# A change to a kernel

A Trainium2 kernel in raw Bass. Each change is traced through the code before it is run; then its result is given, and at the end why.

## The inputs

From the reference program:

~~~python
D_MODEL = 1024
BATCH = 1
SEQ = 256
DEPTH = 2
N_MIXERS = 2
N_A = (DEPTH + 1) // 2
N_B = DEPTH // 2
LRU_WIDTH = D_MODEL
N_LRU_BLOCKS = 4
LRU_BLOCK = LRU_WIDTH // N_LRU_BLOCKS
CONV_WIDTH = 4
LRU_C = 8.0
A_MIN = 0.9
A_MAX = 0.999
HEAD_DIM = 64
N_HEADS = D_MODEL // HEAD_DIM
Q_BLOCK = 128
D_FF = int(math.ceil(8 * D_MODEL / 3 / 256)) * 256
RMS_EPS = 1e-6
DEPTH_2 = 1
MOBA_HEADS = 8
MOBA_HEAD_DIM = 64
MOBA_WIDTH = MOBA_HEADS * MOBA_HEAD_DIM
MOBA_BLOCK = 256
MOBA_TOPK = 3
MOBA_QCHUNK = 128
HGRN_HEADS = 4
HGRN_KDIM = 128
HGRN_VDIM = 128
HGRN_WIDTH = HGRN_HEADS * HGRN_VDIM
HGRN_CHUNK = 64
LOG_DECAY_MASK = -1e4
EXP_CLIP = 30.0
REL_BUCKETS = 32
REL_MAX_DIST = 2048
PLE_DIM = 256
NEG_INF = -1e30
IN_COLS = (MOBA_WIDTH,) * 4 + (HGRN_HEADS * HGRN_KDIM,) * 2 + (HGRN_WIDTH,) * 2 + (D_MODEL,) * 2
IN_WIDTH = sum(IN_COLS)
_drawn_inputs = setup_inputs
def setup_inputs(seed=0):
    out = dict(first_inputs(seed))
    for name, value in second_inputs(seed + 1).items():
        if name != "x":
            out[name + "_2"] = value
    return out
def setup_inputs(seed=0):
    import zlib
    import numpy as np
    out = dict(_drawn_inputs(seed))
    spreads = {}
    factors = {'lru_gate_b': 8.0,
     'q_norm_gain_2': 8.0,
     'k_norm_gain_2': 8.0,
     'hgrn_out_gain_2': 4.085,
     'rel_bias_2': 5.824}
    for name, (base, spread) in spreads.items():
        noise = np.random.default_rng([zlib.crc32(name.encode()), seed]).standard_normal(out[name].shape)
        drawn = base * np.exp(spread * noise) if base else spread * noise
        out[name] = jnp.asarray(drawn.astype(out[name].dtype))
    for name, factor in factors.items():
        out[name] = (out[name] * factor).astype(out[name].dtype)
    return out
~~~

## The kernel

This version passes the check below. Parts that the changes do not touch are left out, as marked.

~~~python
import math
from contextlib import ExitStack
import concourse.bass as bass
from concourse import mybir
F32 = mybir.dt.float32
F32R = mybir.dt.float32r
U32 = mybir.dt.uint32
ALU = mybir.AluOpType
ACT = mybir.ActivationFunctionType
P = 128
S = 256
D = 1024
DT = D // P
FF = 2816
PAIR = 2 * S
CHUNK = 2048
HALF = CHUNK // 2
RAWS = 4
RING = 3
AHEAD = 2
WIDE = 512
NORMS = 6
EPS = 1e-6
# ... lines 24 to 32 left out
STAGES = {}
# ... lines 34 to 82 left out
def parts_done(c, n):
    return n if c == 0 else 2 * c + 2 + n
# ... lines 85 to 87 left out
MIX_WIDE = {4: (2, 0), 5: (2, 1), 10: (6, 0), 11: (6, 1)}
# ... lines 89 to 96 left out
def build(nc, t, out):
    ctx = ExitStack()
    with ctx:
        def sb(name, shape, dt=F32):
            return ctx.enter_context(nc.sbuf_tensor(name, shape, dt))
        def sem(name):
            return ctx.enter_context(nc.semaphore(name))
        raw = sb("raw", [P, RAWS, CHUNK])
        whi = sb("whi", [P, RING, CHUNK], F32R)
        wlo = sb("wlo", [P, RING, CHUNK], F32R)
# ... lines 107 to 110 left out
        xg = sb("xg", [P, 2, PAIR])
        sq = sb("sq", [P, D])
        rs = sb("rs", [P, PAIR])
        diag = sb("diag", [P, 2, P])
        stat = sb("stat", [P, NORMS * 10])
# ... lines 116 to 122 left out
        scaled = over("scaled", 41, [P, 2, D])
# ... lines 124 to 188 left out
        bias = over("bias", 54, [P, 8, S])
# ... lines 190 to 197 left out
        ple = over("ple", 42, [P, 2, D])
# ... lines 199 to 215 left out
        s_x = [sem(f"x_in{n}") for n in range(2)]
        s_ident, s_gain, s_par, s_const, s_p, s_relb = map(
            sem, ("ident_in", "gain_in", "par_in", "const_in", "p_in", "relb_in"))
        raw_full = [[sem(f"raw_full{n}_{half}") for half in range(2)] for n in range(RAWS)]
        hi_done, lo_dve = map(sem, ("hi_done", "lo_dve"))
        chunk_done = sem("chunk_done")
        banks_read = sem("banks_read")
        gain_t, gain_done, par_t, par_done, bkt_done, bkt_out, bias_in, p_t, p_hi, p_lo = map(
            sem, ("gain_t", "gain_done", "par_t", "par_done", "bkt_done", "bkt_out", "bias_in", "p_t", "p_hi",
                  "p_lo"))
        xt_mm, x_hi, x_lo, sq_ready, ms_ready, sd_ready, rt_ready, tok_ready, mean_ready, rs_ready, h2_ready = map(
            sem, ("xt_mm", "x_hi", "x_lo", "sq_ready", "ms_ready", "sd_ready", "rt_ready", "tok_ready",
                  "mean_ready", "rs_ready", "h2_ready"))
        bout_in, fgain_in, hg_ready = map(sem, ("bout_in", "fgain_in", "hg_ready"))
        sp_abs, tap_ready, rc_hi, rc_lo, sq_dve = map(
            sem, ("sp_abs", "tap_ready", "rc_hi", "rc_lo", "sq_dve"))
        first_t, first_hi, first_lo = map(sem, ("first_t", "first_hi", "first_lo"))
        w_first = [sem(f"w_first{n}") for n in range(4)]
# ... lines 234 to 240 stand in the diff
        xt_blocks, xt_pool, xt_act = map(sem, ("xt_blocks", "xt_pool", "xt_act"))
        sig_ready, gt_blocks, gt_turned, gt_moved, g_hi, g_lo, acc_mm, acc_read = map(
            sem, ("sig_ready", "gt_blocks", "gt_turned", "gt_moved", "g_hi", "g_lo", "acc_mm", "acc_read"))
        z_mm, z_read, l_ready, pos_ready, past_t, past_ready, wt_mm, wt_read, arg_ready, w_ready, pv_mm, o_hi, o_lo = map(
            sem, ("z_mm", "z_read", "l_ready", "pos_ready", "past_t", "past_ready", "wt_mm", "wt_read", "arg_ready",
                  "w_ready", "pv_mm", "o_hi", "o_lo"))
        msq, msq_hi, msq_lo, mss, msd, mn_ready, mean_in = map(
            sem, ("msq", "msq_hi", "msq_lo", "mss", "msd", "mn_ready", "mean_in"))
        sc_mm, sc_read, nm_ready, p_exp, p_ready, pt_mm, pt_read, mpv_mm, mpv_read = map(
            sem, ("sc_mm", "sc_read", "nm_ready", "p_exp", "p_ready", "pt_mm", "pt_read",
                  "mpv_mm", "mpv_read"))
        gate_sig, ya_ready, ya_hi, ya_lo = map(sem, ("gate_sig", "ya_ready", "ya_hi", "ya_lo"))
        f_in, f_ready, k_sig, lv_sub, lv_exp, lv_ready, lv_mm, lv_read, lv_zero = map(
            sem, ("f_in", "f_ready", "k_sig", "lv_sub", "lv_exp", "lv_ready", "lv_mm", "lv_read", "lv_zero"))
        yo_mm, yo_sq, yo_sq_lo, yo_mean, yo_sd, yo_read, yb_ready, yb_hi, yb_lo = map(
            sem, ("yo_mm", "yo_sq", "yo_sq_lo", "yo_mean", "yo_sd", "yo_read", "yb_ready", "yb_hi", "yb_lo"))
        mt_mm, m_ready, m_hi, m_lo, pg_mm, pg_sig, fin_ready, y_out = map(
            sem, ("mt_mm", "m_ready", "m_hi", "m_lo", "pg_mm", "pg_sig", "fin_ready", "y_out"))
        dve_own, act_own = sem("dve_own"), sem("act_own")
        w_in = t["lru_w_in"][0].rearrange("(k p) (c n) -> c p k n", p=P, n=S)
        w_gate = [t["lru_gate_w"][0][:, 2 * n:2 * n + 2].rearrange("g n (k p) d -> p g (n k) d", p=P)
                  for n in range(2)]
        w_lru_out = t["lru_w_out"][0].rearrange("(r k p) (c n) -> c r p k n", p=P, k=4, n=WIDE)
        w_ffn_in = t["ffn_w_in"].rearrange("l (r k p) (u q n) -> l q r u p k n", p=P, k=4, u=2, n=S)
        w_ffn_out = t["ffn_w_out"].rearrange("l (k p) (c n) -> l c p k n", p=P, n=WIDE)
        w_qkv = t["attn_w_qkv"][0].rearrange("(k p) (q c n) -> q c p k n", p=P, q=3, n=S)
        w_o = t["attn_w_o"][0].rearrange("(r k p) (c n) -> c r p k n", p=P, k=4, n=WIDE)
        w_mix_wide = t["w_in_2"][0].rearrange("(r k p) (c n) -> c r p k n", p=P, k=4, n=WIDE)
# ... lines 269 to 271 left out
        w_out2 = t["w_out_2"][0].rearrange("(r k p) (c n) -> c r p k n", p=P, k=4, n=WIDE)
        w_ple = t["w_ple_2"][0].rearrange("(k p) n -> p k n", p=P)
        w_pg = t["w_ple_gate_2"][0].rearrange("(r k p) (c n) -> c r p k n", p=P, k=4, n=WIDE)
        block = ctx.enter_context(nc.Block())
        @block.sync
        def _(sp):
            def tiles(c, n):
                return raw[:, c % RAWS, :].rearrange("p (k n) -> p k n", n=n)
            def load(c, dst, src):
# ... lines 281 to 286 stand in the diff
            def stage(name, src, first=0, end=None):
                c0, n, _ = STAGES[name]
                for c in range(first, n if end is None else end):
                    load(c0 + c, tiles(c0 + c, src(c).shape[-1]), src(c))
            def gates(name, n):
                c = STAGES[name][0]
                for g in range(2):
                    sp.wait_ge(lo_dve, parts_done(c - RAWS, (g + 1) * parts(c - RAWS) // 2))
                    sp.dma_start(raw[:, c % RAWS, g * HALF:(g + 1) * HALF].rearrange("p (k n) -> p k n", n=S),
                                 w_gate[n][:, g]).then_inc(raw_full[c % RAWS][g], 16)
            def ffn(layer):
                c0 = STAGES[f"ffn_in{layer}"][0]
                for c in range(2 * FFN_PAIRS):
                    for part in range(2):
                        sp.wait_ge(lo_dve, parts_done(c0 + c - RAWS, part + 1))
                        rows = slice(2 * part, 2 * part + 2)
                        for u in range(2):
                            sp.dma_start(tiles(c0 + c, WIDE)[:, rows, u * S:(u + 1) * S],
                                         w_ffn_in[(layer, *IN_ORDER[c], u)][:, rows])\
                                .then_inc(raw_full[(c0 + c) % RAWS][part], 16)
                    if layer == 0 and c == 3:
                        sp.dma_start(const[:, P:CONST["bucket"]], t["consts"][:, P:CONST["bucket"]])\
                            .then_inc(s_const, 16)
                    if layer == 0 and 14 <= c < 21:
                        sp.wait_ge(s_const, 16)
                        m, first = LEVELS[c - 13], CONST["levels"] + (c - 13) * P
                        sp.dma_start(const[m:, first + P // 2:first + P], t["consts"][0:P - m, first:first + P // 2])\
                            .then_inc(s_turned, 16)
                    if layer == 0 and 6 <= c < 14:
                        sp.wait_ge(bkt_out, 16)
                        sp.dma_start(bias_skew[:, c - 6, :], bass.AP(bias_dram.tensor, (c - 6) * 384, [[0, P], [1, 384]]))\
                            .then_inc(bias_rows, 16)
                c0 = STAGES[f"ffn_out{layer}"][0]
                for c in range(FFN_PAIRS):
                    for part in range(2):
                        n, k = divmod(4 * c + 2 * part, 2 * FFN_PAIRS)
                        sp.wait_ge(lo_dve, parts_done(c0 + c - RAWS, part + 1))
                        sp.dma_start(tiles(c0 + c, WIDE)[:, 2 * part:2 * part + 2], w_ffn_out[layer, n][:, k:k + 2])\
                            .then_inc(raw_full[(c0 + c) % RAWS][part], 16)
            for a in range(2):
# ... lines 327 to 332 stand in the diff
                (0, "b_in", t["lru_b_in"][0].rearrange("(t p) -> t p", p=P)),
                (0, "conv_w", t["lru_conv_w"][0].rearrange("j (t p) -> (j t) p", p=P)),
                (0, "conv_b", t["lru_conv_b"][0].rearrange("(t p) -> t p", p=P)),
                (0, "gate_b", t["lru_gate_b"][0].rearrange("g (t p) -> (g t) p", p=P)),
                (1, "lam", t["lru_lambda"][0].rearrange("(t p) -> t p", p=P)),
# ... lines 338 to 341 left out
            for tile, name, src in rows:
                r0 = COL[name] - tile * N_A
                sp.dma_start(prow[r0:r0 + src.shape[0], tile, :], src).then_inc(s_par, 16)
            for name in ("q_gain", "k_gain"):
                r0 = COL[name] - N_A
# ... lines 347 to 353 stand in the diff
            sp.dma_start(xg[:, :, :].rearrange("p a n -> p (a n)"),
                         bass.AP(t["lru_b_out"].tensor, 0, [[0, P], [1, D]])).then_inc(bout_in, 16)
            gates("gates_a", 0)
            stage("branch_a", lambda c: w_in[0])
            gates("gates_b", 1)
            sp.dma_start(p_tok[:, :, :], t["p_2"][0, 0].rearrange("(a p) d -> p a d", p=P))\
                .then_inc(s_p, 16)
            stage("branch_b", lambda c: w_in[1 + c])
            stage("lru_out", lambda c: w_lru_out[OUT_ORDER[c]])
            ffn(0)
            stage("qkv", lambda c: w_qkv[c % 3, c // 3])
            stage("attn_out", lambda c: w_o[OUT_ORDER[c]])
            ffn(1)
            stage("mix_in", lambda c: w_mix_wide[MIX_WIDE[c]] if c in MIX_WIDE else w_mix[MIX_ORDER[c]])
            stage("up_a", lambda c: w_up["w_up_a_2"][c])
            stage("up_b", lambda c: w_up["w_up_b_2"][c])
            stage("out2", lambda c: w_out2[OUT_ORDER[c]])
            stage("ple", lambda c: w_ple)
            stage("ple_gate", lambda c: w_pg[c // 2, c % 2])
            out_v = out[0].rearrange("(a p) d -> p a d", p=P)
            for j in range(3):
                cols = slice(j // 2 * WIDE, (j // 2 + 1) * WIDE)
                sp.wait_ge(fin_ready, j + 1)
                sp.dma_start(out_v[:, j % 2, cols], h[:, j % 2, cols]).then_inc(y_out, 16)
            for half in range(2):
                cols = slice(WIDE + half * S, WIDE + (half + 1) * S)
                sp.wait_ge(fin_ready, 4 + half)
                sp.dma_start(out_v[:, 1, cols], h[:, 1, cols]).then_inc(y_out, 16)
            sp.wait_ge(y_out, 80)
        @block.tensor
        def _(pe):
            def chunk_ready(i, c):
# ... lines 386 to 392 stand in the diff
                nc.tensor.matmul(dst, wh, lo, start=False, stop=False, skip_group_check=shared)
                return nc.tensor.matmul(dst, wl, hi, start=False, stop=stop, skip_group_check=shared)
            def product_tok(dst, slot, w0, hi, lo, start, stop):
                wh, wl = whi[:, slot, w0:w0 + S], wlo[:, slot, w0:w0 + S]
                nc.tensor.matmul(dst, hi, wh, start=start, stop=False)
# ... lines 398 to 415 left out
            def columns_planes(c, b, between=None):
                for m in range(2):
                    dst = bank[(b + m) % 4]
                    pe.wait_ge(banks_read, b + m + 1)
                    for k in range(DT):
# ... lines 421 to 425 left out
                        nc.tensor.matmul(dst[:, :].rearrange("p (x n) -> p x n", x=2), whi[:, c % RING, w0:w0 + P],
                                         xboth[:, :, k, :], start=k == 0, stop=False, skip_group_check=True)
                        last = nc.tensor.matmul(dst[:, 0:S], wlo[:, c % RING, w0:w0 + P], xhi[:, k, :],
# ... lines 429 to 452 left out
            def product_wide(dst, slot, k, hi, lo, start, stop):
                wh, wl = (w[:, slot, k * WIDE:(k + 1) * WIDE] for w in (whi, wlo))
# ... lines 455 to 471 left out
            def transposes(xn, j, count=None):
                for a in range(2):
                    if count is not None:
                        pe.wait_ge(banks_read, count + a + 1)
                    for m in range(2):
                        f0 = (2 * j + m) * P
                        last = nc.tensor.transpose(bank[X_BANKS[j]][:, m * S + a * P:m * S + (a + 1) * P],
                                                   h[:, a, f0:f0 + P], ident)
                last.then_inc(xt_mm, 1)
            def factor_rows(k):
# ... lines 482 to 487 left out
                if k:
                    last = nc.tensor.matmul(bank[7][:, S:S + 2], cst("anti"), stat[:, 58:60], start=True, stop=True)
                last.then_inc(mean_ready, 1)
            def outputs_wide(name, hi, lo, ready, xn, between={}):
                c0, _, b0 = STAGES[name]
                def part(c, k0, k1):
# ... lines 494 to 513 left out
                part(0, 0, 2)
                part(0, 2, 4)
                part(1, 0, 2)
                part(1, 2, 4)
                part(2, 0, 2)
                part(3, 0, 1)
                part(3, 1, 2)
                part(2, 2, 4)
                part(3, 2, 3)
                transposes(xn, 0, b0 + 4)
                part(3, 3, 4)
# ... lines 525 to 528 left out
                transposes(xn, 3)
            def keep_clock(n):
                for _ in range(n):
                    nc.tensor.matmul(bank[5][:, 0:P], rs[:, 0:P], rs[:, 0:P], start=True, stop=True)
            def first_transposes(a):
                for j in range(4):
# ... lines 535 to 541 stand in the diff
                            last.then_inc(first_t, 1)
# ... lines 543 to 549 stand in the diff
            first_transposes(0)
            first_transposes(1)
            def parameters():
                pe.wait_ge(s_par, 16 * 14)
                nc.tensor.transpose(bank[6][:, 0:N_A], prow[0:N_A, 0, :], ident[0:N_A, 0:N_A])
                nc.tensor.transpose(bank[6][:, N_A:N_A + N_B], prow[0:N_B, 1, :], ident[0:N_B, 0:N_B])\
# ... lines 556 to 579 left out
            c0, _, b0 = STAGES["rec"]
# ... lines 581 to 593 left out
            c0, _, b0 = STAGES["branch_b"]
# ... lines 595 to 599 left out
            def ffn(layer):
                c0, _, b0 = STAGES[f"ffn_in{layer}"]
# ... lines 602 to 638 left out
            c0, _, b0 = STAGES["qkv"]
# ... lines 640 to 701 left out
            c0, _, b0 = STAGES["mix_in"]
# ... lines 703 to 781 left out
            for c in range(24):
                if c == 0:
                    first_two(c0, b0, 4)
                if c in MIX_WIDE:
                    half = MIX_WIDE[c][1]
# ... lines 787 to 811 left out
            c0, _, b0 = STAGES["up_a"]
# ... lines 813 to 820 left out
            def mixed_transposes(c):
                pe.wait_ge(m_ready, 2 * c + 2)
                for n in (2 * c, 2 * c + 1):
                    for m in range(2):
                        f0 = (2 * (n % 2) + m) * P
# ... lines 826 to 841 left out
            c0, _, b0 = STAGES["up_b"]
# ... lines 843 to 855 left out
            c0, _, b0 = STAGES["out2"]
            pe.wait_ge(yo_read, 1)
            outputs_wide("out2", mhi, mlo, m_lo, 5, {(1, 2): lambda: mixed_transposes(1)})
            c0p, _, b0p = STAGES["ple"]
# ... lines 860 to 869 left out
            c0, _, b0 = STAGES["ple_gate"]
# ... lines 871 to 880 left out
            def gate_half(c, half):
                dst = bank[4 + half][:, 0:S]
                for k in range(4):
                    kk = 4 * (c - 2) + k
                    xh, xl = xhi[:, kk, P:], xlo[:, kk, P:]
                    wh, wl = (w[:, (c0 + c) % RING, k * WIDE + half * S:k * WIDE + (half + 1) * S] for w in (whi, wlo))
# ... lines 887 to 890 left out
            for c in range(4):
                chunk_ready(None, c0 + c)
                for a in range(2):
                    if c % 2 == 0:
                        pe.wait_ge(banks_read, b0 + c + a + 1)
                    if c >= 2 and a == 1:
                        for half in range(2):
                            last = gate_half(c, half)
                            if c == 3 and half == 0:
                                last.then_inc(pg_mm, 1)
                        continue
                    last = gate_part(c, a, 0, 4)
                    if c % 2 and a == 0:
                        last.then_inc(pg_mm, 1)
# ... lines 905 to 910 stand in the diff
                nc.gpsimd.tensor_copy(bucket_bias[:, first:end], relb[:, b:b + 1].broadcast_to([8, end - first]))
            nc.gpsimd.tensor_copy(bucket_bias[:, S - 16:S], relb[:, 0:16][:, ::-1]).then_inc(bkt_done, 1)
            pool.wait_ge(hi_done, parts_done(6, 2))
            for c in (7, 8, 9):
                pool.wait_ge(chunk_done, c - RING + 5)
                for n in range(2):
                    part = slice(n * HALF, (n + 1) * HALF)
                    pool.wait_ge(raw_full[c % RAWS][n], landed(c))
                    nc.gpsimd.tensor_copy(whi[:, c % RING, part], raw[:, c % RAWS, part]).then_inc(hi_done, 1)
            def x_moves(xn, half):
                pool.wait_ge(xt_blocks, XT_BLOCKS[xn, half])
                for i in range(2):
                    rows = slice(32 * i, 32 * i + 32)
# ... lines 924 to 927 left out
            for layer in range(2):
                x_moves(1 + 2 * layer, 1)
                for q in range(FFN_PAIRS):
# ... lines 931 to 933 left out
                    for i in range(2):
                        rows = slice(32 * i, 32 * i + 32)
# ... lines 936 to 944 left out
        def _(act):
# ... lines 946 to 950 left out
            def split_part(c, n):
                width = CHUNK // parts(c)
                part = slice(n * width, (n + 1) * width)
                if c == 0:
                    act.wait_ge(w_first[n], 16)
                else:
                    act.wait_ge(raw_full[c % RAWS][n], landed(c))
                nc.scalar.activation(whi[:, c % RING, part], raw[:, c % RAWS, part], ACT.Copy).then_inc(hi_done, 1)
            def split(c):
                if c >= RING:
                    act.wait_ge(chunk_done, c - RING + 5)
                for n in range(parts(c)):
                    split_part(c, n)
# ... lines 964 to 973 left out
            def x_moves(xn, half):
                act.wait_ge(xt_blocks, XT_BLOCKS[xn, half])
                for i in range(2, 4):
                    rows = slice(32 * i, 32 * i + 32)
# ... lines 978 to 981 left out
            def norm_hi(xn, j):
# ... lines 983 to 999 left out
                for m in range(2):
                    if xn == j == 0 and m == 1:
                        act.wait_ge(chunk_done, 1)
                    ins = nc.scalar.activation(xhi[:, 2 * j + m, :], src[m][:, m * S:(m + 1) * S], ACT.Identity,
                                               scale=x_gain(xn, j, m))
# ... lines 1005 to 1007 left out
            def norm_square(n, c, src=h, done=None):
                done = 4 * n + 2 * c if done is None else done
                for a in range(2):
                    k = 10 * n + 2 * c + a
                    if done:
                        act.wait_ge(sq_ready, done + a - 1)
                    nc.scalar.activation(sq[:, a * WIDE:(a + 1) * WIDE], src[:, a, c * WIDE:(c + 1) * WIDE], ACT.Square,
                                         accum_out=stat[:, k:k + 1]).then_inc(sq_ready, 1)
            def norm_squares_two(c):
                norm_square(4, c, h, 16 + 4 * c)
# ... lines 1018 to 1024 stand in the diff
            act.dma_start(prow[0:16, 0, :], t["mix_norm"].rearrange("l (t p) -> (l t) p", p=P))\
# ... lines 1026 to 1042 stand in the diff
            for j in range(4):
                norm_hi(0, j)
                if j < 3:
# ... lines 1046 to 1051 stand in the diff
                link(nc.scalar.activation(sp_a, par[:, COL["lam"]:COL["lam"] + 8], ACT.Abs))
                link(nc.scalar.activation(sp_a, sp_a, ACT.Exp, scale=-1.0))
                nc.scalar.activation(lb_b, lb_a, ACT.Exp)
                nc.scalar.activation(sp_a, sp_a, ACT.Ln, bias=1.0).then_inc(sp_abs, 1)
            def last_tap(j):
                act.wait_ge(chunk_done, STAGES["rec"][0] + j + 5)
                for m in range(2):
                    f = 2 * j + m
                    tap = COL["conv_w"] + 3 * DT + f
                    ins = nc.scalar.activation(rc[:, j, m * S:(m + 1) * S], bank[j][:, m * S:(m + 1) * S],
                                               ACT.Identity, bias=conv_bias[:, f:f + 1],
                                               scale=par[:, tap:tap + 1])
                ins.then_inc(tap_ready, 1)
            def rec_hi(j):
                act.wait_ge(banks_read, STAGES["rec"][2] + j + 5)
                nc.scalar.activation(pair(rchi, j), rc[:, j, :], ACT.Copy).then_inc(rc_hi, 1)
            def gate_sigmoids(name, n0):
                for q in range(4):
# ... lines 1070 to 1074 left out
                    for m in range(2):
                        cols = slice(m * S, (m + 1) * S)
                        f = COL["gate_b"] + DT * (q // 2) + 2 * n + m
                        ins = nc.scalar.activation((rg, ig)[q // 2][:, n, cols], bank[4 + q][:, cols],
                                                   ACT.Sigmoid, bias=par[:, f:f + 1])
                    ins.then_inc(gate_read, 1)
            def gate_decay(n0):
                act.wait_ge(lru_const, 1)
                act.wait_ge(gate_read, 2 * n0 + 4)
                for f in range(2 * n0, 2 * n0 + 4):
                    cols = slice(f % 2 * S, (f % 2 + 1) * S)
                    nc.scalar.activation(av[:, f // 2, cols], rg[:, f // 2, cols], ACT.Exp,
                                         scale=nc8[:, f:f + 1]).then_inc(a_ready, 1)
                for f in range(2 * n0, 2 * n0 + 4):
                    cols = slice(f % 2 * S, (f % 2 + 1) * S)
                    if f == 2 * n0:
                        act.wait_ge(a_ready, 4 * n0 + 4)
                    nc.scalar.activation(rg[:, f // 2, cols], rg[:, f // 2, cols], ACT.Tanh,
                                         scale=hc8[:, f:f + 1]).then_inc(a_ready, 1)
            def gate_root(n0):
                act.wait_ge(a_ready, 4 * n0 + 8)
                for n in (n0, n0 + 1):
                    nc.scalar.activation(rg[:, n, :], rg[:, n, :], ACT.Sqrt).then_inc(mult_ready, 1)
            def branch_gelu(c, j):
                act.wait_ge(chunk_done, c + 5)
                for m in range(2):
                    cols = slice(m * S, (m + 1) * S)
                    f = COL["b_in"] + 2 * j + m
                    ins = nc.scalar.activation(gel[:, j, cols], bank[j][:, cols], ACT.Gelu_apprx_tanh,
                                               bias=par[:, f:f + 1])
# ... lines 1105 to 1137 left out
            act.wait_ge(hi_done, parts_done(9, 2))
# ... lines 1139 to 1153 left out
            c0, _, b0 = STAGES["lru_out"]
# ... lines 1155 to 1166 left out
            def ffn(layer):
                xn = 1 + 2 * layer
                c0, _, b0 = STAGES[f"ffn_in{layer}"]
                def sigmoids(q):
                    act.wait_ge(chunk_done, c0 + unit_end(q) + 5)
                    if q == 0:
                        act.wait_ge(rt_ready, xn + 1)
                    if q >= 2:
                        act.wait_ge(banks_read, b0 + 2 * (q - 2) + 1 + 5)
                    for a in range(2):
                        nc.scalar.activation(sg[:, q % 2, a, :], bank[unit_bank(b0, q, a)][:, 0:S], ACT.Silu,
                                             scale=stat[:, 10 * xn + 8 + a:10 * xn + 9 + a]).then_inc(sig_ready, 1)
                def gate_hi(q):
# ... lines 1180 to 1182 left out
                    for i in range(2, 4):
                        rows = slice(32 * i, 32 * i + 32)
# ... lines 1185 to 1223 left out
                            norm_square(2, 0)
                    if c == 8:
                        norm_hi(xn + 1, 0)
                        norm_hi(xn + 1, 1)
                act.wait_ge(acc_read, 4 * layer + 4)
                if layer:
# ... lines 1230 to 1236 stand in the diff
                else:
                    norm_square(2, 1)
                    norm_root(2)
                nc.scalar.preload_act_table_set("natural_log_exp_and_others")
                if not layer:
                    norm_hi(xn + 1, 2)
                    norm_hi(xn + 1, 3)
            ffn(0)
            c0, _, b0 = STAGES["qkv"]
# ... lines 1246 to 1253 left out
            def log_ends(g):
                link(nc.scalar.activation(whole(ee), whole(ee), ACT.Exp, scale=-1.0))
                for n in range(2):
                    part = ee[:, 2 * n:2 * n + 2, :].rearrange("p a n -> p (a n)")
                    nc.scalar.activation(part, part, ACT.Ln, bias=1.0).then_inc(l_ready, 1)
# ... lines 1259 to 1297 left out
            act.wait_ge(hi_done, parts_done(STAGES["attn_out"][0] + 2, 2))
# ... lines 1299 to 1305 left out
            act.dma_start(bias[:, :, :], src).then_inc(bias_in, 16)
            act.dma_start(fgain[:, :], bass.AP(t["final_norm"].tensor, 0, [[0, P], [1, D]])).then_inc(fgain_in, 16)
            c0, _, b0 = STAGES["attn_out"]
# ... lines 1309 to 1313 left out
            c0, _, b0 = STAGES["mix_in"]
            def sigmoid_to_tmp(c, src):
                act.wait_ge(banks_read, b0 + c + 5)
                nc.scalar.activation(xg[:, c % 2, :], src, ACT.Sigmoid).then_inc(gate_sig, 1)
            def head_square(kind):
                act.wait_ge(banks_read, b0 + 2 * kind + 2 + 4)
                src, dst = ((mq, e_even), (mk, qe))[kind]
                nc.scalar.activation(dst[:, :], whole(src), ACT.Square).then_inc(msq, 1)
                act.wait_ge(msq, kind + 1)
                nc.scalar.activation(square_hi[kind][:, :], dst[:, :], ACT.Copy).then_inc(msq_hi, 1)
            def head_root(kind):
# ... lines 1325 to 1330 left out
                nc.scalar.activation(dst[:, :], dst[:, :], ACT.Exp, scale=-0.5).then_inc(msd, 1)
            def moba_exp(g):
                act.wait_ge(nm_ready, g + 1)
                for n in range(4):
                    for m, (s0, s1) in enumerate(((0, S), (S, 384))):
                        col = 2 * n + m
                        ins = nc.scalar.activation(pp_[:, n, s0:s1], pp_[:, n, s0:s1], ACT.Exp,
                                                   bias=nmx[:, col:col + 1],
                                                   accum_out=sm[:, col:col + 1])
# ... lines 1340 to 1350 left out
            def decay_ln():
                for n in range(HGRN_HEADS):
                    nc.scalar.activation(lf_b[:, n * S:(n + 1) * S], lf_b[:, n * S:(n + 1) * S], ACT.Ln,
                                         scale=lbv[:, n:n + 1], bias=1.0)
                nc.scalar.activation(lf[:, :], lf[:, :], ACT.Ln, bias=1.0).then_inc(f_ready, 1)
            def level(j):
# ... lines 1357 to 1359 left out
                nc.scalar.activation(e[:, :], e[:, :], ACT.Exp, scale=-1.0).then_inc(lv_exp, 1)
# ... lines 1361 to 1366 left out
            for c in range(24):
# ... lines 1368 to 1384 left out
                if c == 10:
                    nc.scalar.activation(whole(kb), whole(fb), ACT.Sigmoid, scale=-1.0).then_inc(k_sig, 1)
# ... lines 1387 to 1408 left out
            for n in range(2):
                cols = slice(n * PAIR, (n + 1) * PAIR)
                nc.scalar.activation(e_even[:, cols], bank[4 + n][:, :], ACT.Square).then_inc(yo_sq, 1)
                nc.scalar.activation(out_sq_hi[:, cols], bank[4 + n][:, :], ACT.Square).then_inc(yo_sq, 1)
# ... lines 1413 to 1418 left out
            for n in range(2):
                cols = slice(n * PAIR, (n + 1) * PAIR)
                nc.scalar.activation(qe[:, cols], qe[:, cols], ACT.Exp, scale=-0.5).then_inc(yo_sd, 1)
# ... lines 1422 to 1426 left out
            c0, _, b0 = STAGES["out2"]
# ... lines 1428 to 1441 left out
            c0, _, b0 = STAGES["ple_gate"]
# ... lines 1443 to 1465 left out
        def _(dve):
# ... lines 1467 to 1473 left out
            def split_part(c, n):
                width = CHUNK // parts(c)
                part = slice(n * width, (n + 1) * width)
                dve.wait_ge(hi_done, parts_done(c, n + 1))
                nc.vector.tensor_tensor(wlo[:, c % RING, part], raw[:, c % RAWS, part],
                                        whi[:, c % RING, part].bitcast(F32), ALU.subtract).then_inc(lo_dve, 1)
# ... lines 1480 to 1491 left out
            def norm_lo(xn, j):
# ... lines 1493 to 1501 left out
                if xn == 5:
                    nc.vector.tensor_tensor(pair(xlo, j), src[0][:, :], pair(xhi, j).bitcast(F32),
                                            ALU.subtract).then_inc(x_lo, 1)
# ... lines 1505 to 1516 left out
            def norm_sum(n):
                dve.wait_ge(sq_ready, 4 * n + 4)
                k = 10 * n
                nc.vector.tensor_tensor(stat[:, k + 4:k + 6], stat[:, k:k + 2], stat[:, k + 2:k + 4], ALU.add)\
                    .then_inc(ms_ready, 1)
            def norm_factor(n):
                dve.wait_ge(sd_ready, n + 1)
                k = 10 * n
                nc.vector.reciprocal(stat[:, k + 8:k + 10], stat[:, k + 6:k + 8]).then_inc(rt_ready, 1)
                dve.wait_ge(rt_ready, n + 1)
            def tok(n, a):
                return stat[:, 10 * n + 8 + a:10 * n + 9 + a]
# ... lines 1529 to 1532 left out
            def factor_rows(k):
                dve.wait_ge(mean_ready, k + 1)
                nc.vector.tensor_scalar(rs[:, :].rearrange("p (o n) -> p o n", o=2),
                                        bank[7][:, 0:S].rearrange("p (o n) -> p o n", o=1)
                                        .broadcast_to([P, 2, S]), float(D), None, ALU.mult).then_inc(rs_ready, 1)
# ... lines 1538 to 1543 left out
            def residual(n, a, src, done):
                cols = slice(n * WIDE, (n + 1) * WIDE)
                nc.vector.tensor_tensor(h[:, a, cols], src[:, :], h[:, a, cols], ALU.add).then_inc(done, 1)
            def residual_wide(name, n):
                c0, _, b0 = STAGES[name]
# ... lines 1549 to 1551 left out
            def x_turn(xn, half):
                cols = slice(half * WIDE, (half + 1) * WIDE)
# ... lines 1554 to 1565 left out
            def evacuate_planes(c, b, dst, scale=None):
                dve.wait_ge(chunk_done, c + 5)
                for m in range(2):
                    ins = nc.vector.tensor_reduce(out=dst[:, m * S:(m + 1) * S], axis=mybir.AxisListType.X, op=ALU.add,
                                                  in_=bank[(b + m) % 4][:, :].rearrange("p (x n) -> p n x", x=2))
                link(ins)
                if scale:
                    ins = nc.vector.scalar_tensor_tensor(out=dst, in0=dst, scalar=scale, in1=rs[:, :], op0=ALU.mult,
                                                         op1=ALU.mult)
                else:
                    ins = nc.vector.tensor_tensor(dst, dst, rs[:, :], ALU.mult)
# ... lines 1577 to 1611 stand in the diff
            link(nc.vector.tensor_tensor(lb_a, par[:, COL["lb"]:COL["lb"] + 4],
                                         par[:, COL["lb"]:COL["lb"] + 4], ALU.subtract))
            b_rec = par[:, COL["b_in"] + DT:COL["b_in"] + 2 * DT]
            taps = [par[:, COL["conv_w"] + n * DT:COL["conv_w"] + (n + 1) * DT] for n in range(4)]
            link(nc.vector.tensor_tensor(conv_bias, taps[0], taps[1], ALU.add))
            for n, weights in ((2, taps[0]), (1, conv_bias)):
                nc.vector.scalar_tensor_tensor(out=edge[:, n, :], in0=weights, scalar=-1.0, in1=b_rec,
                                               op0=ALU.mult, op1=ALU.mult)
            link(nc.vector.tensor_tensor(sp_b, conv_bias, taps[2], ALU.add))
            nc.vector.scalar_tensor_tensor(out=edge[:, 0, :], in0=sp_b, scalar=-1.0, in1=b_rec,
                                           op0=ALU.mult, op1=ALU.mult)
            link(nc.vector.tensor_tensor(conv_bias, sp_b, taps[3], ALU.add))
            link(nc.vector.tensor_tensor(conv_bias, conv_bias, b_rec, ALU.mult))
            link(nc.vector.tensor_tensor(conv_bias, conv_bias, par[:, COL["conv_b"]:COL["conv_b"] + DT],
                                         ALU.add))
            nc.vector.tensor_scalar(q_gain, col("q_gain"), 0.125, None, ALU.mult).then_inc(par_done, 1)
            split(2)
            def lru_constants():
# ... lines 1630 to 1632 left out
                link(nc.vector.tensor_tensor(sp_b, sp_b, sp_a, ALU.add))
                nc.vector.tensor_scalar(hc8, sp_b, 0.5 * LRU_C, None, ALU.mult)
                nc.vector.tensor_scalar(nc8, sp_b, -LRU_C, None, ALU.mult).then_inc(lru_const, 1)
            def bound_constants():
                link(nc.vector.reciprocal(lb_a, lb_b))
                link(nc.vector.tensor_tensor(lb_a, lb_a, lb_b, ALU.mult))
                link(nc.vector.tensor_tensor(lbv, lb_a, lb_a, ALU.subtract))
                nc.vector.tensor_scalar(omlb, lbv, -1.0, 1.0, ALU.mult, ALU.add)
            def convolve(j):
                dve.wait_ge(chunk_done, STAGES["rec"][0] + j + 5)
                dve.wait_ge(tap_ready, j + 1)
                first = rc[:, j, :].rearrange("p (m n) -> p m n", m=2)[:, :, 0:3]
                before = [mark(nc.vector.tensor_tensor(
                    first, first, edge[:, :, 2 * j:2 * j + 2].rearrange("p t f -> p f t"), ALU.add))] * 2
                for tap in (2, 1, 0):
                    marks = []
                    for m in range(2):
# ... lines 1650 to 1653 left out
                        ins = nc.vector.scalar_tensor_tensor(
                            out=dst, in0=bank[j][:, m * S:(m + 1) * S - late], scalar=col("conv_w", tap * DT + f),
                            in1=dst, op0=ALU.mult, op1=ALU.add)
# ... lines 1657 to 1662 left out
            def conv_lo(j):
                dve.wait_ge(rc_hi, j + 1)
                nc.vector.tensor_tensor(pair(rclo, j), rc[:, j, :], pair(rchi, j).bitcast(F32),
                                        ALU.subtract).then_inc(rc_lo, 1)
# ... lines 1667 to 1673 left out
            def split_alone(c, *halves):
                dve.wait_ge(chunk_done, c - RING + 5)
                for n in halves or range(2):
                    part = slice(n * HALF, (n + 1) * HALF)
                    dve.wait_ge(raw_full[c % RAWS][n], landed(c))
                    nc.vector.tensor_copy(whi[:, c % RING, part], raw[:, c % RAWS, part]).then_inc(hi_done, 1)
# ... lines 1680 to 1691 left out
            def output_lo(n):
                dve.wait_ge(y_hi, n + 1)
                nc.vector.tensor_tensor(pair(ylo, n), rc[:, n, :], pair(yhi, n).bitcast(F32),
                                        ALU.subtract).then_inc(y_lo, 1)
# ... lines 1696 to 1740 left out
            nc.vector.tensor_tensor(whole(plo), bank[5][:, :], whole(phi).bitcast(F32),
                                    ALU.subtract).then_inc(p_lo, 1)
            def output_bias(a):
                dve.wait_ge(bout_in, 16)
                nc.vector.tensor_tensor(h[:, a, :], h[:, a, :], whole(xg), ALU.add).then_inc(bias_added, 1)
# ... lines 1746 to 1755 left out
            def ffn(layer):
                xn = 1 + 2 * layer
                c0, _, b0 = STAGES[f"ffn_in{layer}"]
# ... lines 1759 to 1777 left out
                def norm_sum_two():
                    dve.wait_ge(sq_ready, 24)
# ... lines 1780 to 1782 left out
                    nc.vector.scalar_tensor_tensor(out=stat[:, 54:56], in0=stat[:, 44:46], scalar=EPS,
                                                   in1=stat[:, 54:56], op0=ALU.mult, op1=ALU.add)\
                        .then_inc(ms_ready, 1)
# ... lines 1786 to 1788 left out
                    nc.vector.reciprocal(two[:, :, 8:10], two[:, :, 6:8]).then_inc(rt_ready, 1)
                    dve.wait_ge(rt_ready, 5)
                    factor_diagonal(5)
                def gate_lo(q):
                    dve.wait_ge(g_hi, FFN_PAIRS * layer + q + 1)
                    nc.vector.tensor_tensor(glo[:, q, :], turned[q % 2].rearrange("p m n -> p (m n)"), ghi[:, q, :].bitcast(F32),
                                            ALU.subtract).then_inc(g_lo, 1)
# ... lines 1796 to 1850 left out
            c0, _, b0 = STAGES["qkv"]
# ... lines 1852 to 1876 left out
            def outputs(g):
                dve.wait_ge(o_hi, g + 1)
                nc.vector.tensor_tensor(olo[:, g, :], bank[4][:, :], ohi[:, g, :].bitcast(F32),
                                        ALU.subtract).then_inc(o_lo, 1)
# ... lines 1881 to 1920 left out
            c0a, _, b0a = STAGES["attn_out"]
# ... lines 1922 to 1938 left out
            c0, _, b0 = STAGES["mix_in"]
# ... lines 1940 to 1952 left out
            def head_square_lo(kind):
                dve.wait_ge(msq_hi, kind + 1)
                nc.vector.tensor_tensor(square_lo[kind][:, :], (e_even, qe)[kind][:, :],
                                        square_hi[kind][:, :].bitcast(F32), ALU.subtract).then_inc(msq_lo, 1)
# ... lines 1957 to 2009 left out
            def level_start(j):
# ... lines 2011 to 2016 left out
                nc.vector.tensor_tensor(e[:, :].rearrange("p (b t) -> p b t", t=2 * m), v, mid,
                                        ALU.subtract).then_inc(lv_sub, 1)
            def level_factors(j):
# ... lines 2020 to 2023 left out
                if LEVELS[j] == P:
                    def half(x, a):
# ... lines 2026 to 2069 left out
            for c in range(24):
# ... lines 2071 to 2148 left out
                if c == 23:
                    for n in range(2):
                        dve.wait_ge(ya_ready, n + 1)
                        dve.wait_ge(ya_hi, n + 1)
                        nc.vector.tensor_tensor(pair(yalo, n), ya[:, n, :], pair(yahi, n).bitcast(F32),
                                                ALU.subtract).then_inc(ya_lo, 1)
# ... lines 2155 to 2157 left out
            for n in range(2):
                cols = slice(n * PAIR, (n + 1) * PAIR)
                dve.wait_ge(yo_sq, 2 * n + 2)
                nc.vector.tensor_tensor(out_sq_lo[:, cols], e_even[:, cols], out_sq_hi[:, cols].bitcast(F32),
                                        ALU.subtract).then_inc(yo_sq_lo, 1)
# ... lines 2163 to 2173 left out
            c0, _, b0 = STAGES["up_a"]
# ... lines 2175 to 2182 left out
            for n in range(2):
# ... lines 2184 to 2186 left out
                nc.vector.tensor_tensor(pair(yblo, n), ke[:, cols], pair(ybhi, n).bitcast(F32),
                                        ALU.subtract).then_inc(yb_lo, 1)
# ... lines 2189 to 2191 left out
            def mixed_lo(n):
                dve.wait_ge(m_hi, n + 1)
                nc.vector.tensor_tensor(pair(mlo, n), bank[4 + n][:, :], pair(mhi, n).bitcast(F32),
                                        ALU.subtract).then_inc(m_lo, 1)
            c0, _, b0 = STAGES["up_b"]
# ... lines 2197 to 2210 left out
            c0, _, b0 = STAGES["out2"]
# ... lines 2212 to 2221 left out
            c0, _, b0 = STAGES["ple"]
# ... lines 2223 to 2230 left out
            c0, _, b0 = STAGES["ple_gate"]
# ... lines 2232 to 2234 left out
            for n in range(2):
                cols = slice(n * WIDE, (n + 1) * WIDE)
                for a in range(2):
                    if n and a:
                        for half in range(2):
                            part = slice(half * S, (half + 1) * S)
                            cols = slice(WIDE + half * S, WIDE + (half + 1) * S)
                            dve.wait_ge(pg_sig, 4 + half)
# ... lines 2243 to 2297 left out
~~~

## The check

Each version is built for the chip and then run in the instruction-level simulator with its race detector on. The run must end, and the outputs must be finite and agree with the reference within bounds. A version can fail by a data race, a semaphore race, a deadlock, NaN or inf, wrong values, a read of memory that it has not written, or a refusal by the build. The simulator fills memory that was never written with NaN and refuses most reads of bytes that still belong to an earlier tile. The race detector takes semaphore waits and drains, with what follows from them, as order. Queue order serves between TensorE's matmuls and transposes, except in the row-tile case below; on another engine it does not order a compute instruction's write after an earlier compute instruction's read, whatever the distance. It also counts as data races, when nothing orders them, two engines on one PSUM bank and 32-partition quadrant, reads included; two matmuls from different row tiles of one tiling mode into one bank and quadrant; and two Pool instructions in which different Q7 cores both read or both write the same 16 partitions, the cores being counted from each operand's start partition. A wait on an engine's compute instruction covers its earlier compute instructions. Most reads of SBUF or PSUM bytes last written under another tensor's name are refused, padding included.

## Change 1, to the kernel above

~~~diff
--- before.py
+++ after.py
@@ -234,7 +234,8 @@
         bias_rows = sem("bias_rows")
         bias_added = sem("bias_added")
         warm_ready = sem("warm_ready")
-        sd_first, rt_first, x_scaled = map(sem, ("sd_first", "rt_first", "x_scaled"))
+        sd_first, lo_pool, rt_first, x_scaled, x_scaled_pool = map(
+            sem, ("sd_first", "lo_pool", "rt_first", "x_scaled", "x_scaled_pool"))
         s_turned, x_turned = map(sem, ("turned_masks_in", "x_turned"))
         lru_const, gate_mm, gate_read, a_ready, mult_ready, y_ready, y_hi, y_lo = map(
             sem, ("lru_const", "gate_mm", "gate_read", "a_ready", "mult_ready", "y_ready", "y_hi", "y_lo"))
@@ -281,6 +282,8 @@
                 half = dst.shape[1] // 2
                 for part in range(2):
                     if c >= RAWS:
+                        if c == RAWS:
+                            sp.wait_ge(lo_pool, part + 1)
                         sp.wait_ge(lo_dve, parts_done(c - RAWS, (part + 1) * parts(c - RAWS) // 2))
                     rows = slice(part * half, (part + 1) * half)
                     sp.dma_start(dst[:, rows], src[:, rows]).then_inc(raw_full[c % RAWS][part], 16)
@@ -327,6 +330,7 @@
                 sp.dma_start(h[:, a, :], t["x"][0, a * P:(a + 1) * P, :]).then_inc(s_x[a], 16)
             for n in range(4):
                 sp.dma_start(tiles(0, S)[:, 2 * n:2 * n + 2, :], w_in[4][:, 2 * n:2 * n + 2, :]).then_inc(w_first[n], 16)
+            stage("rec", lambda c: w_in[4 + c], 1, 2)
             rows = (
                 (0, "ffn_norm", t["ffn_norm"].rearrange("l (t p) -> (l t) p", p=P)),
                 (0, "final_norm", t["final_norm"].rearrange("(t p) -> t p", p=P)),
@@ -347,7 +351,6 @@
                 for half in range(2):
                     sp.dma_start(prow[r0:r0 + 1, 1, 64 * half:64 * half + 64],
                                   t[name[0] + "_norm_gain_2"]).then_inc(s_par, 16)
-            stage("rec", lambda c: w_in[4 + c], 1, 2)
             sp.dma_start(relb, t["rel_bias_2"].rearrange("b h -> h b"), allow_slow_non_contiguous=True).then_inc(s_relb, 16)
             stage("rec", lambda c: w_in[4 + c], 2)
             sp.wait_ge(sq_dve, 1)
@@ -386,7 +389,10 @@
                 part_ready(c, parts(c))
             def part_ready(c, n):
                 pe.wait_ge(hi_done, parts_done(c, n))
-                pe.wait_ge(lo_dve, parts_done(c, n))
+                if c:
+                    pe.wait_ge(lo_dve, parts_done(c, n))
+                else:
+                    pe.wait_ge(lo_dve if n % 2 else lo_pool, (n + 1) // 2)
             def product(dst, slot, w0, hi, lo, start, stop, shared=False):
                 wh, wl = whi[:, slot, w0:w0 + P], wlo[:, slot, w0:w0 + P]
                 nc.tensor.matmul(dst, wh, hi, start=start, stop=False, skip_group_check=shared)
@@ -535,7 +541,10 @@
                     for m in range(2):
                         f0 = (2 * j + m) * P
                         if f0 % WIDE == 0:
-                            pe.wait_ge(x_scaled, 2 * a + f0 // WIDE + 1)
+                            if a and f0:
+                                pe.wait_ge(x_scaled_pool, 1)
+                            else:
+                                pe.wait_ge(x_scaled, 2 * a + f0 // WIDE + 1)
                         last = nc.tensor.transpose(bank[FIRST_BANKS[j][m]][:, m * S + a * P:m * S + (a + 1) * P],
                                                    scaled[:, a, f0:f0 + P], ident)
                         if a and j == 0 and m == 0:
@@ -543,7 +552,7 @@
                     if a:
                         last.then_inc(chunk_done, 1)
             pe.wait_ge(warm_ready, 1)
-            keep_clock(13)
+            keep_clock(12)
             pe.wait_ge(s_ident, 16)
             pe.wait_ge(s_gain, 16)
             nc.tensor.transpose(bank[4][:, 0:16], prow[0:16, 0, :], ident[0:16, 0:16]).then_inc(gain_t, 1)
@@ -905,6 +914,14 @@
                 last.then_inc(chunk_done, 1)
         @block.gpsimd
         def _(pool):
+            pool.wait_ge(rt_ready, 1)
+            nc.gpsimd.tensor_scalar(scaled[:, 1, WIDE:], h[:, 1, WIDE:], stat[:, 9:10], None, ALU.mult)\
+                .then_inc(x_scaled_pool, 1)
+            for n in (1, 3):
+                part = slice(n * S * 2, (n + 1) * S * 2)
+                pool.wait_ge(hi_done, n + 1)
+                nc.gpsimd.tensor_tensor(wlo[:, 0, part], raw[:, 0, part], whi[:, 0, part].bitcast(F32),
+                                        ALU.subtract).then_inc(lo_pool, 1)
             pool.wait_ge(s_relb, 16)
             nc.gpsimd.memset(bucket_bias[:, S:], MASKED)
             for b, first, end in bucket_runs():
@@ -1018,7 +1035,7 @@
                 act.wait_ge(hg_ready, 2 * c + 2)
                 norm_square(5, c, hg, 18 + 4 * c)
             def norm_root(n):
-                act.wait_ge(ms_ready, n + 1)
+                act.wait_ge(ms_ready, n)
                 nc.scalar.activation(stat[:, 10 * n + 6:10 * n + 8], stat[:, 10 * n + 4:10 * n + 6], ACT.Sqrt,
                                      scale=1.0 / D, bias=eps).then_inc(sd_ready, 1)
             act.dma_start(const[:, 0:P], t["consts"][:, 0:P]).then_inc(s_ident, 16)
@@ -1026,17 +1043,15 @@
                 .then_inc(s_gain, 16)
             nc.scalar.preload_act_table_set("sqrt_and_others")
             act.wait_ge(s_x[0], 16)
-            nc.scalar.activation(sq[:, 0:WIDE], h[:, 0, 0:WIDE], ACT.Square, accum_out=stat[:, 0:1]).then_inc(sq_ready, 1)
-            act.wait_ge(ms_ready, 1)
+            nc.scalar.activation(sq[:, 0:WIDE], h[:, 0, 0:WIDE], ACT.Square,
+                                 scale=1.0 / math.sqrt(D), accum_out=stat[:, 0:1]).then_inc(sq_ready, 1)
             act.wait_ge(sq_dve, 1)
-            nc.scalar.activation(stat[:, 6:7], stat[:, 2:3], ACT.Sqrt, scale=1.0 / D, bias=stat[:, 4:5])\
+            act.wait_ge(sq_ready, 1)
+            nc.scalar.activation(stat[:, 6:7], stat[:, 2:3], ACT.Sqrt, scale=1.0 / D, bias=stat[:, 0:1])\
                 .then_inc(sd_first, 1)
             act.wait_ge(s_x[1], 16)
-            act.wait_ge(sq_ready, 1)
             nc.scalar.activation(sq[:, :], h[:, 1, :], ACT.Square, accum_out=stat[:, 1:2]).then_inc(sq_ready, 1)
             act.wait_ge(sq_ready, 2)
-            act.sem_inc(sq_ready, 1)
-            act.sem_inc(sq_ready, 1)
             nc.scalar.activation(stat[:, 7:8], stat[:, 1:2], ACT.Sqrt, scale=1.0 / D, bias=eps).then_inc(sd_ready, 1)
             split_part(0, 0)
             act.wait_ge(gain_done, 1)
@@ -1046,6 +1061,8 @@
                     split_part(0, j + 1)
             split(1)
             split(2)
+            act.sem_inc(sq_ready, 1)
+            act.sem_inc(sq_ready, 1)
             act.wait_ge(par_done, 1)
             def decay_constants():
                 nc.scalar.preload_act_table_set("natural_log_exp_and_others")
@@ -1230,7 +1247,7 @@
                     norm_squares_two(1)
                     norm_hi(xn + 1, 2)
                     norm_hi(xn + 1, 3)
-                    act.wait_ge(ms_ready, 5)
+                    act.wait_ge(ms_ready, 4)
                     two = stat[:, 40:60].rearrange("p (n x) -> p n x", x=10)
                     nc.scalar.activation(two[:, :, 6:8], two[:, :, 4:6], ACT.Sqrt, scale=1.0 / D)\
                         .then_inc(sd_ready, 1)
@@ -1577,35 +1594,36 @@
                 ins.then_inc(banks_read, 2)
             def read(b):
                 dve.wait_ge(banks_read, b + 5)
-            def scale_tokens(a):
-                for half in range(2):
+            def scale_tokens(a, halves):
+                for half in range(halves):
                     cols = slice(half * WIDE, (half + 1) * WIDE)
                     nc.vector.tensor_scalar(scaled[:, a, cols], h[:, a, cols], tok(0, a), None, ALU.mult).then_inc(x_scaled, 1)
             nc.vector.memset(eps, EPS)
             nc.vector.memset(rs[:, 0:P], 1.0).then_inc(warm_ready, 1)
             dve.wait_ge(s_x[0], 16)
-            nc.vector.tensor_tensor_reduce(out=xg[:, 0, :], in0=h[:, 0, WIDE:], in1=h[:, 0, WIDE:], scale=1.0, scalar=0.0,
+            nc.vector.tensor_tensor_reduce(out=xg[:, 0, :], in0=h[:, 0, WIDE:], in1=h[:, 0, WIDE:], scale=1.0, scalar=D * EPS,
                                            op0=ALU.mult, op1=ALU.add, accum_out=stat[:, 2:3]).then_inc(sq_dve, 1)
-            dve.wait_ge(sq_ready, 1)
-            nc.vector.tensor_scalar(stat[:, 4:5], stat[:, 0:1], 1.0 / D, EPS, ALU.mult, ALU.add).then_inc(ms_ready, 1)
             dve.wait_ge(sd_first, 1)
             nc.vector.reciprocal(stat[:, 8:9], stat[:, 6:7]).then_inc(rt_first, 1)
             dve.wait_ge(rt_first, 1)
-            scale_tokens(0)
+            scale_tokens(0, 2)
             dve.wait_ge(gain_t, 1)
             nc.vector.tensor_copy(par[:, 0:16], bank[4][:, 0:16]).then_inc(gain_done, 1)
             dve.wait_ge(sd_ready, 1)
             nc.vector.reciprocal(stat[:, 9:10], stat[:, 7:8]).then_inc(rt_ready, 1)
             dve.wait_ge(rt_ready, 1)
-            scale_tokens(1)
+            scale_tokens(1, 1)
             split_part(0, 0)
             dve.wait_ge(gain_done, 1)
             for j in range(4):
                 norm_lo(0, j)
-                if j < 3:
-                    split_part(0, j + 1)
+                if j == 1:
+                    split_part(0, 2)
                 dve.wait_ge(x_lo, j + 1)
                 dve.sem_inc(banks_read, 1)
+            dve.wait_ge(lo_pool, 2)
+            for _ in range(2):
+                dve.sem_inc(lo_dve, 1)
             split(1)
             dve.wait_ge(par_t, 1)
             link(nc.vector.tensor_copy(par[:, 16:], bank[6][:, 16:N_A + N_B]))
~~~

### Trace

1. Hunks in order.
- Semaphores `lo_pool` and `x_scaled_pool` are new.
- SP `load` gains `if c == RAWS: sp.wait_ge(lo_pool, part + 1)`.
- The DMAs of rec chunk 1 move ahead of the parameter rows.
- PE `part_ready` alternates `lo_dve` and `lo_pool` for chunk 0.
- `first_transposes` waits on `x_scaled_pool` for the last half of token tile 1; `keep_clock` goes from 13 to 12.
- Pool gains one `scaled` half and two `wlo` quarters of chunk 0.
- The `ms_ready` waits drop by one.
- The first ScalarE statistics change their scaling; two `sem_inc(sq_ready)` move after `split(2)`.
- VectorE loses one statistic op, one scale half and two quarters, and gains a `lo_pool` wait with two `lo_dve` bumps.

2. First norm arithmetic. ScalarE accumulates the squares of h/sqrt(1024) over the first 512 columns into stat 0, that is sum/D. VectorE accumulates the second half into stat 2 with `scalar=D * EPS`. Sqrt takes `stat2 * 1/D + stat0`, so the root covers sum/D + EPS if the scalar seeds the reduction, which its use with 0.0 fits but does not prove. Stat 0 is a bias read on the engine that wrote it, and `act.wait_ge(sq_ready, 1)` stands before it. Stat 2 is closed by `sq_dve`. The `eps` memset is earlier on VectorE than the `sq_dve` increment, so the later use of `eps` is covered. Stat 4 has no printed reader for norm 0.

3. Counts of `ms_ready`. VectorE used to give 1 for norm 0; now norm 1 gives 1, norm 2 gives 2, norm 3 gives 3 and the paired norm gives 4. `norm_root(n)` waits n and the paired root waits 4. These agree. `sq_ready` still reaches 4 before norm 1: 1 and 2 from the squares, then two bumps after `act.wait_ge(sq_ready, 2)`. The first later wait in `norm_square(1, 0)` is for 4 + 0 - 1 = 3, on the same engine in queue order behind those bumps.

4. The `scaled` writes. VectorE increments `x_scaled` to 1 and 2 for a = 0, and to 3 for a = 1, half 0. PE waits 1 at a=0 f0=0, 2 at a=0 f0=512, 3 at a=1 f0=0, and `x_scaled_pool` 1 at a=1 f0=512. Can Pool read h before its DMA lands? Pool waits `rt_ready` 1, whose reciprocal follows `sd_ready` 1, whose Sqrt follows `act.wait_ge(s_x[1], 16)`. That chain also gives stat 9. Later VectorE writes of h come after `dve.wait_ge(lo_pool, 2)`, which covers Pool's earlier instruction. The operands are SBUF only, which the Trainium skill's GPSIMD page permits.

5. Quarters of chunk 0. `parts_done(0, n)` is n and there are four `w_first` parts, so the width is 512. Pool covers n=1 as 512:1024 and n=3 as 1536:2048, since `n * S * 2` is n * 512. VectorE covers 0 and 2. Pool waits `hi_done` 2 and 4, VectorE 1 and 3. ScalarE produces them in that order. No deadlock: beyond the DMAs of x and the weights and the first norm's statistics, ScalarE's hi parts need at most the printed transposes and the gain.

6. PE waits for chunk 0: n=1 gives `lo_dve` 1, n=2 gives `lo_pool` 1, n=3 gives `lo_dve` 2, n=4 gives `lo_pool` 2. These match if every n is called; the calling lines of rec are left out.

7. Could the two `dve.sem_inc(lo_dve, 1)` overtake quarter 2's own increment and meet a wait for 2? Quarter 2 is issued at j=1. The following `norm_lo(0, 2)` increments `x_lo`, and `dve.wait_ge(x_lo, 3)` covers everything before it. So `lo_dve` is 2 before the bumps make 3 and 4. No semaphore race here.

8. Who overwrites raw slot 0? Chunk 4 does, because RAWS is 4. Which stage is chunk 4? The STAGES table is left out, but SP issues rec with `w_in[4 + c]` out of 8 column groups, so rec is chunks 0 to 3; then comes `gates("gates_a", 0)`, `branch_a` with one, `gates_b`, and `branch_b` with three. Pool waits `parts_done(6, 2)` and then takes 7, 8, 9, which fits gates_b = 6 and branch_b = 7..9. So gates_a is chunk 4.

9. Does the new wait in `load` apply to it? `gates` does not call `load`; it has its own lines:
`sp.wait_ge(lo_dve, parts_done(c - RAWS, (g + 1) * parts(c - RAWS) // 2))` and then the DMA into `raw[:, c % RAWS, g * HALF:(g + 1) * HALF]`. `branch_a` enters `load` with c=5, where `c == RAWS` is false. The added `lo_pool` wait is therefore never emitted.

10. Run `gates` for g=0: c - RAWS = 0, the wait is `lo_dve` >= 1*4//2 = 2, and the DMA writes raw slot 0, columns 0:1024. The readers of those columns are ScalarE quarters 0 and 1, VectorE quarter 0, and Pool quarter 1 (512:1024). `lo_dve` 2 now means VectorE quarters 0 and 2. Does that imply Pool's quarter 1? Up to quarter 2 VectorE has waited for `gain_t`, `sd_ready`, `gain_done`, `x_lo` and `hi_done` 3. ScalarE's third hi part follows `norm_hi(0, 1)`, which depends on PE's transposes. Those can wait on `x_scaled_pool` 1, but that is Pool's tensor_scalar, ahead of quarter 1. The products that wait on `lo_pool` come after all the first transposes, and nothing printed before quarter 2 waits on them. Some of `norm_lo` and `norm_hi` is left out, yet neither is changed, and `lo_pool` is new, so they cannot wait on it.

11. SP's other waits before gates_a: `sq_dve` 1 only, far earlier. So the DMA's write of 512:1024 and Pool's read of `raw[:, 0, 512:1024]` have no order between them.

12. For g=1: `lo_dve` >= 4, reached only by the bumps after `dve.wait_ge(lo_pool, 2)`. Pool quarter 3 is ordered there; only g=0 is open.

13. Remaining places. Slot 0 of `wlo` is reused by chunk 3 behind `chunk_done`, following PE's reads. The moved rec chunk 1 uses raw slot 1, fresh, with no wait needed. `prow` and `s_par` counts stay the same.

14. Weighing: the arithmetic and counts hold. The one fault is the gates_a half-0 load, ordered against VectorE but not against Pool's quarter 1. It does not depend on a particular schedule for a detector that works from order, even if Pool usually finishes in time. The forecast is a data race on raw.

Verdict before the run: it fails with a data race (chance of passing: 6 in 100).

### Result

The version failed with a data race.

~~~text
RaceCondition: Single-core race (core 0)
WRITE(raw) without proper synchronization with prior op READ(raw) which is Pool instruction #7, but this WRITE is only synchronized with Pool instructions through #4. The current op is SDMA packets on HWDGE queue of SP (qSPDynamicHW) engines 0,1,2,3,4,5,6,7,8,9,10,11,12,13,14,15 (#28 on engine 0).
Prior Instruction I-5930 :  PL TensorTensor wait:S[hi_done]>=2 out=[dt.float32r@wlo_set+512:[[6144, 128], [1, 512]]] in=[dt.float32@raw_set+512:[[8192, 128], [1, 512]], dt.float32@whi_set+512:[[6144, 128], [1, 512]]] op=AluOpType.subtract  update:S[lo_pool]++1
Current Instruction I-162 :  SP DMACopy wait:S[lo_dve]>=2 out=[dt.float32@raw_set:[[8192, 128], [256, 4], [1, 256]]] in=[dt.float32@in_lru_gate_w_set:[[256, 128], [32768, 4], [1, 256]]] queue=qSPDynamicHW mode=Copy oob_is_err=True cce_op=AluOpType.bypass single_packet=False ant_dge_precooked=True  update:S[raw_full0_0]+=16
~~~

## Trying a fix

Steps 9 and 10 found this fault: `raw_full0_0`, `lo_dve` at 2 and `in_lru_gate_w` identify SP's `gates` for chunk 4, half 0; Pool #7 is its read of `raw` from column 512. The wait on `lo_pool` belongs in `gates`, since `load` never emits it.

~~~diff
--- before.py
+++ after.py
@@ -283,6 +283,4 @@
                 for part in range(2):
                     if c >= RAWS:
-                        if c == RAWS:
-                            sp.wait_ge(lo_pool, part + 1)
                         sp.wait_ge(lo_dve, parts_done(c - RAWS, (part + 1) * parts(c - RAWS) // 2))
                     rows = slice(part * half, (part + 1) * half)
@@ -295,4 +293,6 @@
                 c = STAGES[name][0]
                 for g in range(2):
+                    if c == RAWS:
+                        sp.wait_ge(lo_pool, g + 1)
                     sp.wait_ge(lo_dve, parts_done(c - RAWS, (g + 1) * parts(c - RAWS) // 2))
                     sp.dma_start(raw[:, c % RAWS, g * HALF:(g + 1) * HALF].rearrange("p (k n) -> p k n", n=S),
~~~

`lo_pool` 1 covers Pool's quarter 1 before half 0 is overwritten, and 2 covers quarter 3 before half 1. Pool's two subtractions depend on `rt_ready` and `hi_done`, never on chunk 4, so no cycle arises. No count changes, and `gates_b` is untouched. The remaining risk is a second fault hidden behind the first, in the left-out reuse of `scaled` or in the moved `sq_ready` bumps; the printed orders there look sound. Chance of passing: 88 in 100.

The patched version passed the check.

The patched version passed, though not run on a chip, so the order of both halves of the `gates_a` load satisfies the detector. The patch cures the fault: SP now waits for Pool's read before it refills the slot. For g=1 the new wait repeats what `lo_dve` 4 already implied. Only a guard that never ran is removed, and the split over Pool stays. The run tested neither hunk alone.

## Why change 1 failed

The deciding rule comes from the Trainium skill's architecture overview: engines synchronise only through semaphores, and unsynchronised access to the same memory is a real hazard. Before the change VectorE made all four quarters, so its count of 2 covered quarters 0 and 1, the whole half being refilled. A chip could subtract from overwritten weights if Pool falls far enough behind; how often it would was not measured.

The trace in hindsight. The forecast before the first run was right, and by the real cause. Steps 9 and 10 decided it and hold. The message bears out the columns, the semaphore value and the Pool quarter.

Step 8 had to infer the chunk number, since STAGES is left out; the message's DMA from the gate weights into raw slot 0, with its wait for 2, confirms it. Step 6 rested on unseen calls, step 10 partly on unseen parts of `norm_lo` and `norm_hi`, and step 2 left open whether `scalar=D * EPS` seeds the reduction. The patched version keeps the quarter waits and passes, which supports step 6, and the message, with Pool covered only through #4, closes step 10. It keeps the arithmetic too, but that shows only that the values stay within the check's bounds: an epsilon as small as 1e-6 might be lost without leaving them, so whether the scalar seeds the reduction stays open.

To carry over. When part of a buffer's reads moves to another engine with its own semaphore, find every routine that refills that slot, and run its chunk numbers by hand to see that each refill is ordered after the moved reads, by a wait on the new semaphore that is really emitted there or by another wait that implies it, as `lo_dve` 4 does for the second half here.
